# A change to a kernel

A Trainium2 kernel in raw Bass. Each change is traced through the code before it is run; then its result is given, and at the end why.

## The inputs

From the reference program:

~~~python
D_MODEL = 1024
BATCH = 1
SEQ = 256
DEPTH = 1
GRID_W = 64
CTX_LEN = 256
EPS = 1e-6
RET_HEADS = 4
RET_QK_DIM = 128
RET_V_DIM = 256
RET_QK_WIDTH = RET_HEADS * RET_QK_DIM
RET_V_WIDTH = RET_HEADS * RET_V_DIM
RET_CHUNK = 128
ROPE_BASE = 10000.0
HY_WIDTH = 512
HY_SHORT = 3
HY_POS_DIM = 33
HY_BANDS = (HY_POS_DIM - 1) // 2
HY_FFN = 64
HY_DECAY_TARGET = 1e-2
HY_FAST_PCT = 0.3
HY_SLOW_PCT = 1.5
N_GROUPS = 4
EXPERTS_PER_GROUP = 8
N_EXPERTS = N_GROUPS * EXPERTS_PER_GROUP
TOP_K = 2
EXPERT_HIDDEN = 512
MOE_BLOCK = 128
IN_WIDTH = 2 * RET_QK_WIDTH + 2 * RET_V_WIDTH + 3 * HY_WIDTH + 2 * D_MODEL
IN_SPLITS = (RET_QK_WIDTH, 2 * RET_QK_WIDTH, 2 * RET_QK_WIDTH + RET_V_WIDTH, 2 * RET_QK_WIDTH + 2 * RET_V_WIDTH, 2 * RET_QK_WIDTH + 2 * RET_V_WIDTH + 3 * HY_WIDTH, 2 * RET_QK_WIDTH + 2 * RET_V_WIDTH + 3 * HY_WIDTH + D_MODEL)
DEPTH_2 = 2
GROUP_W = D_MODEL // N_GROUPS
HEAD_DIM = 64
N_HEADS = GROUP_W // HEAD_DIM
NA_WIN_ROWS = 8
NA_WIN_COLS = 16
def setup_inputs(seed=0):
    out = dict(first_inputs(seed))
    for name, value in second_inputs(seed + 1).items():
        if name != "x":
            out[name + "_2"] = value
    return out
def setup_inputs(seed=0):
    import zlib
    import numpy as np
    out = dict(_drawn_inputs(seed))
    spreads = {}
    factors = {'norm1_g': 3.118,
     'norm2_g': 2.702,
     'b_in': 4.908,
     'hy_conv_b': 6.227,
     'hy_ffn_b1': 8.0,
     'hy_ffn_freq': 7.681,
     'hy_ffn_b2': 8.0,
     'router_group_b': 8.0,
     'router_expert_b': 7.102,
     'norm1_g_2': 8.0,
     'norm2_g_2': 4.669,
     'na_rpb_2': 59.807,
     'sgu_ln_g_2': 8.0,
     'sgu_ln_b_2': 8.0,
     'sgu_b_2': 8.0,
     'diff_lq1_2': 8.0,
     'diff_lk1_2': 8.0,
     'diff_lq2_2': 8.0,
     'diff_lk2_2': 8.0,
     'diff_subln_g_2': 64.0,
     'final_g_2': 9.064}
    for name, (base, spread) in spreads.items():
        noise = np.random.default_rng([zlib.crc32(name.encode()), seed]).standard_normal(out[name].shape)
        drawn = base * np.exp(spread * noise) if base else spread * noise
        out[name] = jnp.asarray(drawn.astype(out[name].dtype))
    for name, factor in factors.items():
        out[name] = (out[name] * factor).astype(out[name].dtype)
    return out
~~~

## The kernel

This version passes the check below. Parts that the changes do not touch are left out, as marked.

~~~python
from contextlib import ExitStack, contextmanager
import math
import numpy as np
import concourse.bass as bass
from concourse import mybir
F32 = mybir.dt.float32
ALU = mybir.AluOpType
ACT = mybir.ActivationFunctionType
AX_X = mybir.AxisListType.X
P = 128
D = 1024
DT = D // P
# ... lines 13 to 16 left out
HEADS = 4
# ... lines 18 to 21 left out
HY = 512
HYT = HY // P
HY_POS = 33
HY_FFN = 64
# ... lines 26 to 33 left out
IN_W = 2 * QK_W + 2 * V_W + 3 * HY + 2 * D
LAYERS = 2
# ... lines 36 to 39 left out
D_FF = 4 * D
# ... lines 41 to 43 left out
NCOLS = 512
# ... lines 45 to 55 left out
def offsets(table):
    out, at = {}, 0
    for name, n in table:
        out[name] = (at, n)
        at += n
    return out, at
def build(nc, a, out):
    ctx = ExitStack()
    with ctx:
# ... lines 65 to 68 left out
        bank = [ctx.enter_context(nc.psum_tensor(f"bank{i}", [P, 512], F32)) for i in range(8)]
        def wide(name, j, *layer, n=NCOLS):
            w = a[name]
            for i in layer:
                w = w[i]
            return w[j].rearrange("p (k n) -> p k n", n=n)
        chunks = []
        def plan(name, views):
            first = len(chunks)
            chunks.extend(views)
            at[name] = (first, len(views))
        at = {}
        def plan_both(name, views, beside, after):
            at[name], at[name + "_beside"] = [], []
            rest = list(beside)
            for i, v in enumerate(views):
                at[name].append(len(chunks))
                chunks.append(v)
                for _ in range(after[i]):
                    at[name + "_beside"].append(len(chunks))
                    chunks.append(rest.pop(0))
            assert not rest
        ADA0 = 4
        PAIRS = FT // 2
        LATE_CHUNKS = range(5, 12)
        ROW_CHUNKS = [(1, j) for j in range(4)] + [(0, j) for j in range(3)] + [(None, j) for j in range(8)]
        def features_first(name, j):
            return a[name][j].rearrange("p (i k) -> p i k", k=D)
        plan("ada", [wide("ada_w", j) for j in range(ADA0)])
        IN_CHUNKS = [0, 1, 4, 5, 2, 3, 6, 7, 8, 9, 10, 11, 12]
# ... lines 99 to 110 stand in the diff
            return wide("w_ff2_2", i, l, n=P)[:, h * FT // 2:(h + 1) * FT // 2, :]
        plan_both("ada2_router", [wide("ada_w_2", 8, 0)], in2_views[0][0:2], [2])
# ... lines 113 to 119 left out
        ctx_views.update({divmod(CTX_OUT // 2 + j, 2): wide("w_out_2", j, 0, n=GW) for j in range(4)})
        ff_at = [(g, b) for g in range(CTX_FF, CTX_END) for b in range(3 if g in CTX_THREE else 2)][0:32]
        ctx_views.update({ff_at[j]: wide("w_ff1_2", j, 0, n=GW) for j in range(16)})
        ctx_views.update({ff_at[16 + 2 * j + b]: ff2_half(0, j, b) for j in range(8) for b in range(2)})
        KV_SECTIONS = (2, 3)
        ctx_views.update({(CTX_END - 1, b): in2_views[1][s] for b, s in enumerate(KV_SECTIONS)})
# ... lines 126 to 129 left out
        ctx_chunk = {(-1, b): at["ada2_router_beside"][b] for b in range(2)}
# ... lines 131 to 150 left out
        in_tmp = {expert_chunk[0, 0, 3, k]: 4 * k for k in range(2)}
# ... lines 152 to 156 left out
        plan("ada2_tail", [wide("ada_w_2", 4, 1)])
        for l in range(LAYERS):
            in_chunk.append({})
            for _, section in IN_ORDER[l]:
# ... lines 161 to 163 left out
            plan_both(f"out2_{l}", [wide("w_out_2", j, l, n=GW) for j in range(4)], [], [0] * 4)
            late = [features_first("ada_wT_2_1", j) for j in LATE_CHUNKS]
            beside = [late[0:4], late[5:7]][l]
            plan_both(f"ff1_{l}", [wide("w_ff1_2", j, l, n=GW) for j in range(16)], beside,
                      [int(j % 4 == 1 and j // 4 < len(beside)) for j in range(16)])
            beside = [late[4:5], []][l]
            plan_both(f"ff2_{l}", [a["w_ff2_pairs"][l, j].rearrange("p (u m) -> p u m", u=2) for j in range(PAIRS)], beside,
# ... lines 171 to 173 left out
        for c, v in enumerate(chunks):
            if c in in_tmp:
# ... lines 176 to 191 left out
        freed = {}
        settled = set()
        issued = [0]
        def chunk_tile(c, cols):
            n = chunks[c].shape[1] * chunks[c].shape[2]
            if c in in_tmp:
                return tmp[:, in_tmp[c]:in_tmp[c] + 4, :].rearrange("p a c -> p (a c)").rearrange("p (k n) -> p k n", n=cols)
            return ring[:, slot_of[c] * SLOT:slot_of[c] * SLOT + n].rearrange("p (k n) -> p k n", n=cols)
        def wait_chunk(pe, c):
            if c in in_tmp:
                pe.wait_ge(S("tmp_loaded"), 32)
                return
            pe.wait_ge(slot_loaded[slot_of[c]], 16 * load_no[c])
        def load_ahead(sp, last, upto=None):
            while issued[0] < (len(chunks) if upto is None else upto):
                c = issued[0]
                if c in in_tmp:
                    sp.wait_ge(S("moe_gather"), 1)
                    sp.dma_start(chunk_tile(c, chunks[c].shape[2]), chunks[c]).then_inc(S("tmp_loaded"), 16)
                    issued[0] += 1
                    continue
                if before_it[c] and before_it[c][-1] > last:
                    break
                for b in before_it[c]:
                    if b not in settled:
                        sp.wait_ge(*freed[b])
                sp.dma_start(chunk_tile(c, chunks[c].shape[2]), chunks[c]).then_inc(slot_loaded[slot_of[c]], 16)
                issued[0] += 1
# ... lines 220 to 224 left out
        def S(name):
            if name not in sems:
                if spare:
                    sems[name] = spare.pop()
                else:
                    sems[name] = sem(f"signal{made[0]}")
                    made[0] += 1
                counts[name] = 0
            return sems[name]
        @contextmanager
        def stage():
            with nc.Block() as block:
                if retired:
                    @block.gpsimd
                    def _(pool):
# ... lines 240 to 242 left out
            settled.update(freed)
# ... lines 244 to 276 left out
        mods = [sb(f"mod{i}", [P, 48, 2]) for i in range(1 + LAYERS)]
# ... lines 278 to 288 left out
        class Modulations:
# ... lines 290 to 296 left out
            def pe(self, pe, c, turns=True):
                chunk, _, pair = self.jobs[c]
                wait_chunk(pe, chunk)
                w = chunk_tile(chunk, NCOLS)
                if c >= self.depth:
                    pe.wait_ge(S(self.parted), c - self.depth + 1)
                for k in range(DT):
                    for j in range(4):
                        mm = pe.matmul(self.sum_bank(c)[32 * j:32 * j + 32, 0:P], cond_pair[:, pair, k, :],
                                       w[:, k, j * P:(j + 1) * P], start=k == 0, stop=k == DT - 1)
                mm.then_inc(S(self.chunk), 1)
                freed[chunk] = (S(self.chunk), c + 1)
                if c >= 1 and turns:
                    self.turn(pe, c - 1)
                if c == len(self.jobs) - 1 and turns:
                    self.turn(pe, c)
            def turn(self, pe, c):
                pe.wait_ge(S(self.parted), c + 1)
                if c >= self.depth:
                    pe.wait_ge(S(self.added), c - self.depth + 1)
                pe.transpose(self.turned[c % self.depth][:, 0:P], self.part[c % self.depth][:, 0:P], self.ident)\
                    .then_inc(S(self.turns), 1)
            def act(self, act, c):
                act.wait_ge(S(self.chunk), c + 1)
                if c >= self.depth:
                    act.wait_ge(S(self.turns), c - self.depth + 1)
                nc.scalar.copy(self.part[c % self.depth][:, 0:P], self.sum_bank(c)[:, 0:P]).then_inc(S(self.parted), 1)
            def dve(self, dve, c):
                for n in ([c - 1] if c >= 1 else []) + ([c] if c == len(self.jobs) - 1 else []):
                    self.pairs(dve, n)
            def pairs(self, dve, n):
                dve.wait_ge(S(self.turns), n + 1)
                pairs = self.turned[n % self.depth][:, 0:P].rearrange("p (j c) -> p j c", j=4)[:, :, 0:2]
                nc.vector.tensor_copy(self.jobs[n][1], pairs).then_inc(S(self.added), 1)
# ... lines 331 to 351 left out
        with ExitStack() as b1:
            rows = sb("rows", [P, n_rows], b1)
# ... lines 354 to 370 left out
            HR = sb("HR", [P, 2, HY], mid)
            HS = sb("HS", [P, 2, HY], mid)
# ... lines 373 to 375 left out
            with ExitStack() as br:
# ... lines 377 to 380 left out
                with ExitStack() as qkv:
# ... lines 382 to 388 left out
                    turns = scratch[0:HY_FFN, 2 * T:3 * T]
# ... lines 390 to 441 left out
                    cond_rows = {0: row_of(tmp[:, 6:8, :]), 2: row_of(gates[:, 12:16, :]), 3: row_of(tmp[:, 0:2, :])}
# ... lines 443 to 454 left out
                    def weigh(dve, s):
# ... lines 456 to 462 left out
                        nc.vector.scalar_tensor_tensor(out=w if m == len(conds) - 1 else products_out, in0=w, scalar=1.0,
                                                       in1=cond_rows[conds[m]], op0=ALU.mult, op1=ALU.mult,
                                                       accum_out=mod[:, first + i, m:m + 1]).then_inc(S("weighed"), 1)
# ... lines 466 to 475 left out
                    def short_conv(dve, n):
# ... lines 477 to 483 left out
                        dve.wait_ge(S("in_evac_v"), sum(e == "v" for e, _ in evac))
# ... lines 485 to 494 left out
                    with stage() as block:
# ... lines 496 to 498 left out
                        def _(pe):
# ... lines 500 to 562 left out
                        def _(sp):
# ... lines 564 to 582 left out
                        def _(dve):
                            do = in_turn(dve, "dve_order")
                            def quarter_sum(squares, loaded, count, added):
                                dve.wait_ge(S(loaded), count)
# ... lines 587 to 624 left out
                                all_of(dve, *[nc.vector.tensor_scalar(D_of(h), two_tiles(E1("after")), log_g[:, h:h + 1], None,
                                                                      ALU.mult) for h in range(HEADS)])
# ... lines 627 to 671 left out
                            for part, op in enumerate((ALU.add, ALU.subtract)):
# ... lines 673 to 675 left out
                            for i, (e, f) in enumerate(evac):
# ... lines 677 to 681 left out
                                if i == N_KEYS + TT:
                                    butterfly(dve, (HR, HS), [bank[5], bank[7]], "hy_even", "hy_spec", "hy_spec_out")
# ... lines 684 to 686 left out
                                if i == N_KEYS + TT:
                                    dve.wait_ge(S("cond_rows"), 3)
# ... lines 689 to 691 left out
                            add_ada_bias(mods[0], 4 * ADA0, 48, col("ada_b", 4 * ADA0, 48 - 4 * ADA0), 1)
                            add_ada_bias(mods[1], 36, 48, col("ada_b_2", 36, 12))
                            add_ada_bias(mods[2], 0, 16, col("ada_b_2", 48, 16))
                        @block.scalar
                        def _(act):
# ... lines 697 to 702 left out
                            def root(b, part, summed, done):
                                act.wait_ge(S(summed), 1)
                                nc.scalar.activation(rstd[:, part], b[:, 0:T], ACT.Sqrt, bias=eps[:, 0:1], scale=1.0 / D)\
# ... lines 706 to 712 left out
                            act.dma_start(row("decay"), a["rows"][:, QK_W + V_W:].to_broadcast([P, 2 * HEADS]))\
# ... lines 714 to 718 left out
                            act.dma_start(router_b[:, :], a["router_rows"].to_broadcast([P, GROUPS + EXPERTS]))\
# ... lines 720 to 722 left out
                            for pair in range(2):
                                i = nc.scalar.activation(cond_pair[:, pair, :, 0:2], conds[:, :, 2 * pair:2 * pair + 2], ACT.Silu)
# ... lines 725 to 745 left out
                            for i, (e, f) in enumerate(evac):
# ... lines 747 to 757 left out
                                if i == N_KEYS:
                                    for j, H in enumerate((HR, HS)):
# ... lines 760 to 765 left out
                                if i == N_KEYS + 1:
                                    act.wait_ge(S("cond_rows_loaded"), 48)
                                    for m in (0, 2, 3):
                                        nc.scalar.activation(cond_rows[m], cond_rows[m], ACT.Silu).then_inc(S("cond_rows"), 1)
# ... lines 770 to 777 left out
                    z = hyT[:, HYT:2 * HYT, 1:T + 1]
                    x0 = hyT[:, 2 * HYT:3 * HYT, 1:T + 1]
                    zt = rows[:, 0:2 * HY].rearrange("p (t c) -> p t c", t=TT)
                    ZR = V[:, TT, :].rearrange("p (f c) -> p f c", f=2)
                    ZS = V[:, TT + 1, :].rearrange("p (f c) -> p f c", f=2)
                    cross = Dm[:, 0:HEADS, :].rearrange("p (f b) t -> p f (b t)", f=2)
# ... lines 784 to 793 stand in the diff
                                pe.wait_ge(S("ret_sq"), h + 1)
                                for m in range(2):
                                    mm = pe.matmul(bank[4 + h % 2][:, 0:T], ones[:, :], ret_sq[:, h, m * T:(m + 1) * T],
                                                   start=m == 0, stop=m == 1)
                                mm.then_inc(S("ret_sum"), 1)
                            for n, src in enumerate((qT, kT)):
# ... lines 800 to 803 left out
                            for t in range(TT):
                                for n in range(HYT):
# ... lines 806 to 821 left out
                            for j, table in enumerate(("dft_c", "dft_s")):
# ... lines 823 to 825 left out
                            for h in range(HEADS):
                                if h < 2:
                                    pe.wait_ge(S("state_out"), 2 * HEADS - 1 + h)
                                else:
                                    pe.wait_ge(S("scores_out"), h - 1)
                                for t in range(TT):
                                    mm = pe.matmul(bank[4 + h % 2][:, t * T:(t + 1) * T], kT[:, h, t * P:(t + 1) * P],
# ... lines 833 to 839 stand in the diff
                                pe.wait_ge(S("scores_out"), h + 1)
                                for m in range(2):
                                    dst = bank[h][:, m * T:(m + 1) * T]
                                    vs = h * VD + m * P
                                    for t in range(TT):
                                        pe.matmul(dst, V[:, t, vs:vs + P], SD[:, TT * h + t, :], start=t == 0, stop=False)
                                    pe.matmul(dst, ST[:, h, m * P:(m + 1) * P], qF[:, h, :], start=False, stop=False)
                                    mm = pe.matmul(dst, ST[:, HEADS + h, m * P:(m + 1) * P], qB[:, h, :], start=False, stop=True)
                                mm.then_inc(S("ret"), 1)
                                if h >= 1:
# ... lines 850 to 888 stand in the diff
                                    mm = pe.matmul(bank[i % 4][:, 0:T], w[:, k, (i % 4) * P:(i % 4 + 1) * P], oT[:, k, :],
                                                   start=k == 0, stop=k == DT - 1)
                                mm.then_inc(S("mix_tile"), 1)
# ... lines 892 to 898 stand in the diff
                                w = chunk_tile(c, NCOLS)
                                for k in range(DT):
# ... lines 901 to 905 left out
                                if i % 4 == 3:
                                    freed[c] = (S("out_tile"), i + 1)
                                if i == 3:
# ... lines 909 to 924 stand in the diff
                            load_ahead(sp, at["ada2_router"][0], min(in_tmp))
                        @block.vector
                        def _(dve):
                            do = in_turn(dve, "dve_order")
                            tt, stt = nc.vector.tensor_tensor, nc.vector.scalar_tensor_tensor
                            def add_out(i):
                                dve.wait_ge(S("out_tile"), i + 1)
                                stt(out=xT[:, i, :], in0=bank[i % 4][:, 0:T], scalar=mods[0][:, 16 + i, 0:1], in1=xT[:, i, :],
# ... lines 933 to 948 left out
                            bc = lambda r: r.rearrange("p (a t) -> p a t", a=1).to_broadcast([P, 2, T])
                            for n, src in enumerate((qT, kT)):
# ... lines 951 to 958 left out
                            for d, dst in enumerate((qF, qB)):
# ... lines 960 to 963 left out
                            for h in range(HEADS):
                                dve.wait_ge(S("scores"), h + 1)
# ... lines 966 to 972 stand in the diff
                            all_of(dve, tt(HS[:, :, :], ZR, HS[:, :, :], ALU.mult))
                            all_of(dve, tt(ZR, ZR, HR[:, :, :], ALU.mult), tt(ZS, ZS, HR[:, :, :], ALU.mult))
                            all_of(dve, tt(ZR, ZR, cross, ALU.subtract), tt(HS[:, :, :], HS[:, :, :], ZS, ALU.add))
                            for e, op in enumerate((ALU.add, ALU.subtract)):
                                tt(cross[:, e, :], ZR[:, 0, :], ZR[:, 1, :], op).then_inc(S("y_spec"), 1)
                                tt(ZS[:, 1 - e, :], HS[:, 0, :], HS[:, 1, :], op).then_inc(S("y_spec"), 1)
                            def read_out(h):
                                r = ret_r[:, h, :]
                                dve.wait_ge(S("ret_root"), h + 1)
                                all_of(dve, nc.vector.reciprocal(r, r))
                                src, g = of_head(h), gT[:, 2 * h:2 * h + 2, :]
                                all_of(dve, tt(src, src, bc(r), ALU.mult))
# ... lines 985 to 991 stand in the diff
                                all_of(dve, stt(out=by_token, in0=by_token, scalar=col("skip", n),
# ... lines 993 to 1007 stand in the diff
                            gain_of(mods[0], 32, col("norm2_g", 0, 8), 0)
                            for i in range(DT):
                                dve.wait_ge(S("mix_tile"), DT + i + 1)
# ... lines 1011 to 1019 stand in the diff
                                    dve.wait_ge(S("ctx_sq_added"), j)
                                tt(tmp[:, 0:m, xs], tmp[:, 0:m, xs], tmp[:, m:2 * m, xs], ALU.add)\
                                    .then_inc(S("ctx_sq_added"), 1)
# ... lines 1023 to 1028 stand in the diff
                                if k % 2 == 0:
                                    add_out(4 + k // 2)
                                    if k <= 4:
                                        add_square(3 + k // 2)
                                if k == 7:
# ... lines 1034 to 1040 stand in the diff
                            act.dma_start(router_e, a["router_e"]).then_inc(S("router_loaded"), 16)
                            for d, (dst, table) in enumerate(((qF, "to_here"), (qB, "to_end"))):
                                for h in range(HEADS):
# ... lines 1044 to 1054 left out
                                nc.scalar.copy(ST[:, n, :], bank[4 + n % 2][:, 0:VD]).then_inc(S("state_out"), 1)
                            ada.act(act, 1)
                            for j, Z in enumerate((ZR, ZS)):
# ... lines 1058 to 1064 stand in the diff
                                    act.wait_ge(S("scores_out"), HEADS)
                                nc.scalar.activation(ret_r[:, h, :], bank[4 + h % 2][:, 0:T], ACT.Sqrt, bias=eps[:, 0:1],
                                                     scale=1.0 / VD).then_inc(S("ret_root"), 1)
                            for h in range(HEADS):
# ... lines 1069 to 1072 left out
                                nc.scalar.copy(src, bank[h][:, :].rearrange("p (a t) -> p a t", a=2)).then_inc(S("ret_out"), 1)
                                act.wait_ge(S("ret_out"), h + 1)
                                nc.scalar.activation(ret_sq[:, h, :].rearrange("p (a t) -> p a t", a=2), src, ACT.Square)\
# ... lines 1076 to 1085 stand in the diff
                                    .then_inc(S("ctx_sq"), 1)
                            for i in range(4):
                                act.wait_ge(S("out_added"), i + 1)
                                nc.scalar.activation(tmp[:, i, cs], xT[:, i, :], ACT.Square).then_inc(S("x_sq"), 1)
                            act.wait_ge(S("ctx_sum"), 1)
                            nc.scalar.activation(rstd[:, cs], bank[4][:, 0:T], ACT.Sqrt, bias=eps[:, 0:1], scale=1.0 / D)\
                                .then_inc(S("ctx_root"), 1)
                            for k in range(DT):
                                act.wait_ge(S("ctx_unit"), k + 1)
                                nc.scalar.activation(hT[:, k, cs], hT[:, k, cs], ACT.Identity, bias=mods[1][:, k, 1:2])
                                if k % 2 == 1:
# ... lines 1097 to 1103 stand in the diff
        with ExitStack() as b2:
            c2 = sb("c2", [P, n_c2], b2)
            sgu_b = sb("sgu_b", [P, LAYERS, 2, P], b2)
# ... lines 1107 to 1166 left out
            def ctx_tile(pe, i, products, part=0, parts=1):
# ... lines 1168 to 1170 left out
                for n, (w, x) in enumerate(products):
# ... lines 1172 to 1183 left out
            def ctx_pe(pe, g, i):
# ... lines 1185 to 1188 left out
                if g < CTX_IN + 4:
                    n = 4 * (g + 1) + i
                    if n < OUT_TILE:
                        w = chunk_tile(c, GW)
# ... lines 1193 to 1201 left out
                        if i % 2 == 1:
                            freed[c] = (K("tile"), n + 1)
# ... lines 1204 to 1227 left out
                elif 0 <= 4 * g + i - CTX_OUT < DT:
                    n = 4 * g + i - CTX_OUT
                    w = chunk_tile(c, GW)
# ... lines 1231 to 1238 left out
                    if i % 2 == 1:
                        freed[c] = (K("tile"), OUT_TILE + n + 1)
                elif 0 <= ff_step(g, i) < 32:
                    n = ff_step(g, i)
                    w = chunk_tile(c, GW)
# ... lines 1244 to 1246 left out
                    if i % 2 == 1:
                        freed[c] = (K("tile"), FF1_TILE + n + 1)
                elif ff_step(g, i) >= 32:
                    n, part = divmod(ff_step(g, i) - 32, 4)
                    w = chunk_tile(c, P)
# ... lines 1252 to 1255 left out
                    if part == 1:
                        mm.then_inc(K("ff2_half"), 1)
                        freed[c] = (K("ff2_half"), n + 1)
                    if part == 3:
                        freed[c] = (K("tile"), FF2_TILE + n + 1)
                elif g == KV_GROUP:
                    w = chunk_tile(c, GW)
# ... lines 1263 to 1379 left out
            def attend_pe(pe, s):
# ... lines 1381 to 1408 left out
                if 2 <= s < UNITS + 2:
# ... lines 1410 to 1420 left out
                    mm.then_inc(K("turn"), 1)
# ... lines 1422 to 1441 left out
            def attend_act(act, s):
                if s < UNITS:
                    if s >= 2:
                        act.wait_ge(K("turn"), s - 1)
                    for m in range(2):
                        act.wait_ge(K("max"), 2 * s + m + 1)
                        nc.scalar.activation(prob[s % 2][:, m, :], score_bank(s, m), ACT.Exp,
                                             scale=-1.0, bias=stat[:, s % 2, 0, m:m + 1],
                                             accum_out=stat[:, s % 2, 1, m:m + 1]).then_inc(K("exp"), 1)
# ... lines 1451 to 1455 left out
                if 2 <= s < UNITS + 2:
                    kind, h, t = unit(s - 2)
                    act.wait_ge(K("turn"), s - 1)
# ... lines 1459 to 1529 left out
            with ExitStack() as s:
# ... lines 1531 to 1572 left out
                with stage() as block:
                    @block.tensor
                    def _(pe):
# ... lines 1576 to 1600 left out
                        def turn(q):
                            pe.wait_ge(S("moe_hid"), q + 1)
                            for h in range(HT):
                                mm = pe.transpose(up[0][:, h * NS:(h + 1) * NS], hid[:, h * P:(h + 1) * P], ident)
                            mm.then_inc(S("moe_turn"), 1)
# ... lines 1606 to 1757 left out
                    def _(sp):
                        sp.dma_start(rows2[:, :], a["rows2"].to_broadcast([P, n_rows2])).then_inc(K("tables"), 16)
                        sp.dma_start(c2[:, :], a["const2"]).then_inc(K("tables"), 16)
                        for h in range(2):
                            sp.dma_start(sgu_b[h * HD:(h + 1) * HD, :, :, :],
                                         a["sgu_b"][h:h + 1].to_broadcast([HD, LAYERS, 2, P])).then_inc(K("tables"), 16)
# ... lines 1764 to 1766 left out
                    def _(act):
                        def rows(q):
# ... lines 1769 to 1793 left out
                        with if_over(act):
                            with act.Fori(0, QUADS) as q:
                                with act.Fori(0, QUAD) as x:
                                    with act.Fori(0, HT) as h:
# ... lines 1798 to 1807 left out
                                        nc.scalar.activation(silu, bank[5][:, 0:T], ACT.Silu).then_inc(S("over_act"), 1)
                        rows(0)
                        for q in range(QUADS + 1):
# ... lines 1811 to 1825 left out
                            nc.scalar.activation(hid[:, :], up[0][:, :], ACT.Silu).then_inc(S("moe_silu"), 1)
# ... lines 1827 to 1853 left out
                    def _(dve):
                        def rows(q):
# ... lines 1856 to 2136 left out
            with stage() as block:
# ... lines 2138 to 2140 left out
                def _(pe):
# ... lines 2142 to 2166 left out
                    def attend(l, s):
# ... lines 2168 to 2208 left out
                        if 2 <= s < UNITS + 2:
# ... lines 2210 to 2213 left out
                            for m in range(2 if unit_x(u)[0] == "na" else 1):
# ... lines 2215 to 2219 left out
                                mm.then_inc(S("turn"), 1)
# ... lines 2221 to 2301 left out
                    def turn(l, c, added, first, tokens, which=range(4)):
                        pe.wait_ge(S("ff2_added"), ADDS * l + added)
                        for i in which:
                            mm = pe.transpose(turned_bank(first + i)[:, tokens:tokens + P], c[:, i * P:(i + 1) * P], ident)
                        return mm
                    def up_couple(l, p):
                        wait_chunk(pe, at[f"ff1_{l}"][p])
# ... lines 2309 to 2324 left out
                    def feed_forward(l):
# ... lines 2326 to 2364 left out
                        for name in SEVEN[:-1]:
# ... lines 2366 to 2370 left out
                            if name == "S1T1":
                                turn(l, C11, 5, 0, 0).then_inc(S("ff2_turned"), 1)
# ... lines 2373 to 2379 left out
                        turn(l, C12, 8, 4, 0, (0, 1)).then_inc(S("ff2_turned"), 1)
                        turn(l, C12, 9, 4, 0, (2, 3)).then_inc(S("ff2_turned"), 1)
# ... lines 2382 to 2401 left out
                def _(sp):
# ... lines 2403 to 2408 left out
                    sp.dma_start(cond_row[:, :], a["cond_rows"][2:3, :].to_broadcast([P, D])).then_inc(S("cond_row_loaded"), 16)
# ... lines 2410 to 2416 left out
                def _(act):
# ... lines 2418 to 2435 left out
                    def attend(l, s):
# ... lines 2437 to 2442 left out
                        if s < UNITS:
                            if s >= 2:
                                act.wait_ge(S("turn"), TURNS * l + turned(s - 2))
                            for m in range(2):
                                act.wait_ge(S("max"), 2 * UNITS * l + 2 * s + m + 1)
                                nc.scalar.activation(prob_x[s % 2][:, m, :], att_bank(s, m)[:, :], ACT.Exp, scale=-1.0,
                                                     bias=stat_x[:, s % 2, 0, m:m + 1],
                                                     accum_out=stat_x[:, s % 2, 1, m:m + 1]).then_inc(S("exp"), 1)
                        if 2 <= s < UNITS + 2:
                            u = s - 2
                            kind, h, t = unit_x(u)
                            for m in range(2 if kind == "na" else 1):
                                act.wait_ge(S("turn"), TURNS * l + (turned(u - 1) if u else 0) + m + 1)
# ... lines 2456 to 2461 left out
                    def root(count):
                        act.wait_ge(S("norm_sum"), count)
                        nc.scalar.activation(rstd[:, xs], sum_bank(count - 1), ACT.Sqrt, bias=eps[:, 0:1], scale=1.0 / D)\
                            .then_inc(S("root"), 1)
                    def shifted(mod, sh, count):
                        for k in range(DT):
                            act.wait_ge(S("scaled"), count + k + 1)
# ... lines 2469 to 2480 left out
                    for l in range(LAYERS):
                        mod = mods[1 + l]
                        for n in range(len(TILES[l])):
                            in_evac(l, n)
                            if l == 0 and n == 3:
                                act.wait_ge(S("cond_row_loaded"), 16)
                                nc.scalar.activation(cond_row[:, :], cond_row[:, :], ACT.Silu).then_inc(S("cond_row"), 1)
# ... lines 2488 to 2530 left out
                def _(dve):
# ... lines 2532 to 2611 left out
                    def sums(l, j):
# ... lines 2613 to 2616 left out
                        wait_chunk(dve, at[f"ff2_{l}"][j])
# ... lines 2618 to 2644 left out
                    def up_summed(l, p):
                        q = up_quarters(l, p)
                        before = UP_SUMS * (coupled(l, p) - 1)
                        wait_chunk(dve, at[f"ff1_{l}"][p])
# ... lines 2649 to 2700 left out
                    def late_weigh(s):
# ... lines 2702 to 2708 left out
                        stt(out=w, in0=w, scalar=1.0, in1=cond_row[:, :], op0=ALU.mult, op1=ALU.mult,
                            accum_out=mods[2][:, 4 * LATE_CHUNKS[n] + i, 0:1]).then_inc(S("late_weighed"), 1)
# ... lines 2711 to 2723 left out
                    for l in range(LAYERS):
# ... lines 2725 to 2745 left out
                        gain_of(mods[1 + l], 32, col("norm2_g_2", 8 * l, 8))
                        all_of(dve, nc.vector.tensor_copy(x_raw[:, :, T:T + 1], mods[1 + l][:, 24:32, 0:1]))
# ... lines 2748 to 2777 left out
                        for j in range(2, PAIRS):
# ... lines 2779 to 2783 left out
                            if j == 10:
                                lo, hi = ((16, 4 * LATE_CHUNKS[0] + LATE_SECOND), (4 * LATE_CHUNKS[0] + LATE_SECOND, 48))[l]
                                dve.wait_ge(S("late_weighed"), (LATE_SECOND, len(late_steps))[l])
                                all_of(dve, add_ada_bias(mods[2], lo, hi, col("ada_b_2", 48 + lo, hi - lo), 1))
                        combine(l)
                        if l == 0:
                            gain_of(mods[2], 8, col("norm1_g_2", 8, 8))
# ... lines 2791 to 2862 left out
def rows_first(w):
    return w.T.reshape(-1, 4, P, D).transpose(0, 2, 1, 3).reshape(-1, P, 4 * D)
# ... lines 2865 to 2867 left out
def kernel(**inputs):
# ... lines 2869 to 2891 left out
    arrays = {
        "xT": tokens_last(x["x"]), "ctxT": tokens_last(x["ctx"]),
        "conds": np.stack([v.reshape(DT, P).T for v in (x["c"], x["c_ctx"], x["c_2"], x["c_ctx_2"])], -1),
        "cols": np.concatenate([column(g[n]) for n, _ in COLS], 1),
        "rows": np.concatenate([r[n].reshape(1, -1) for n, _ in ROWS], 1),
        "rows2": np.concatenate([r2[n].reshape(1, -1) for n, _ in ROWS2], 1), "ctx2T": tokens_last(x["ctx_2"]),
# ... lines 2898 to 2903 stand in the diff
        "hy_vec": np.stack([x["hy_ffn_b1"][0], x["hy_ffn_freq"][0], x["hy_ffn_b2"][0]], -1),
        "router_g": x["router_group_w"][0].reshape(DT, P, -1).transpose(1, 0, 2),
        "router_e": x["router_expert_w"][0].reshape(DT, P, -1).transpose(1, 0, 2),
        "rpb": rpb, "sgu_b": sgu_b, "sgu_wT": x["sgu_w_2"].transpose(3, 0, 1, 2),
        "ada_w": tiles(x["ada_w"][0][:, 0:2 * D], NCOLS), "w_in": tiles(x["w_in"][0], NCOLS), "ret_w_o": tiles(x["ret_w_o"][0], NCOLS),
        "hy_w_o": tiles(x["hy_w_o"][0], D), "w_out": tiles(x["w_out"][0], NCOLS),
        "expert_w1": up_pieces(x["expert_w1"][0]), "expert_w3": up_pieces(x["expert_w3"][0]),
        "expert_w2": x["expert_w2"][0].reshape(QUADS, QUAD, HT, P, 2, D // 2).transpose(0, 2, 4, 3, 1, 5)
                     .reshape(QUADS, 2 * HT, P, SLOT),
        "ada_w_2": tiles(x["ada_w_2"], NCOLS), "w_in_2": tiles(x["w_in_2"], GW),
        "w_out_2": tiles(x["w_out_2"], GW), "w_ff1_2": tiles(x["w_ff1_2"], GW), "w_ff2_2": tiles(x["w_ff2_2"], P),
        "w_ff2_pairs": x["w_ff2_2"].reshape(LAYERS, 2, FT // 2, P, D).transpose(0, 2, 3, 1, 4).reshape(LAYERS, FT // 2, P, 2 * D),
# ... lines 2916 to 2922 left out
    return np.ascontiguousarray(got.transpose(1, 0, 2).reshape(D, T).T).reshape(1, T, D)
~~~

## The check

Each version is built for the chip and then run in the instruction-level simulator with its race detector on. The run must end, and the outputs must be finite and agree with the reference within bounds. A version can fail by a data race, a semaphore race, a deadlock, NaN or inf, wrong values, a read of memory that it has not written, or a refusal by the build. The simulator fills memory that was never written with NaN and refuses most reads of bytes that still belong to an earlier tile.

## Change 1, to the kernel above

~~~diff
--- before.py
+++ after.py
@@ -99,12 +99,12 @@
         plan_both("in", [wide("w_in", j) for j in IN_CHUNKS],
                   [features_first(("ada_wT_2_0", "ada_wT_2_1", "ada_wT")[-1 if l is None else l], j) for l, j in ROW_CHUNKS],
                   [0, 0, 1, 2, 2, 1, 2, 1, 1, 1, 2, 1, 1])
-        plan_both("ada2_mix", [wide("ada_w_2", j, 0) for j in range(6)], [], [0] * 6)
-        plan("hy_o", [wide("hy_w_o", 0, n=D)])
-        plan_both("ada2_late", [wide("ada_w_2", j, 0) for j in range(6, 8)], [], [0] * 2)
-        at["ada2_mix"] += at["ada2_late"]
-        plan("ret_o", [wide("ret_w_o", j) for j in range(2)])
-        plan("out", [wide("w_out", j) for j in range(2)])
+        MIX_PRODUCTS, MIX_ROWS = range(4), range(4, 8)
+        plan("ada2_mix", [wide("ada_w_2", j, 0) for j in MIX_PRODUCTS])
+        mix_rows = [features_first("ada_wT_2_m", j - MIX_ROWS[0]) for j in MIX_ROWS]
+        plan_both("hy_o", [wide("hy_w_o", 0, n=D)], mix_rows[0:1], [1])
+        plan_both("ret_o", [wide("ret_w_o", j) for j in range(2)], mix_rows[1:3], [1, 1])
+        plan_both("out", [wide("w_out", j) for j in range(2)], mix_rows[3:4], [1, 0])
         SECTIONS = D_IN // GW
         in2_views = [[wide("w_in_2", j, l, n=GW) for j in range(SECTIONS)] for l in range(LAYERS)]
         def ff2_half(l, i, h):
@@ -784,10 +784,36 @@
                     mixed = hT[:, :, xs]
                     of_head = lambda h: (qT if h < 2 else kT)[:, 2 * (h % 2):2 * (h % 2) + 2, :]
                     ada = Modulations([(c, mods[1][:, 4 * n:4 * n + 4, :], 1)
-                                       for n, c in enumerate(at["ada2_mix"] + at["ada2_router"][0:1])],
+                                       for n, c in [(j, at["ada2_mix"][0] + j) for j in MIX_PRODUCTS]
+                                       + [(8, at["ada2_router"][0])]],
                                       bank[6:7], bank[7:8], [rows[:, 2 * HY:2 * HY + 512]], ident)
                     MIX = 2 * DT
+                    LAST = len(ada.jobs) - 1
+                    mix_rows_at = at["hy_o_beside"] + at["ret_o_beside"] + at["out_beside"]
+                    mix_steps = [(n, i, m) for n in range(len(MIX_ROWS)) for i in range(4) for m in range(2)]
+                    mix_cond = [HR[:, :, :].rearrange("p a c -> p (a c)"), HS[:, :, :].rearrange("p a c -> p (a c)")]
+                    mix_products = rows[:, 0:D]
+                    def mix_weigh(dve, count):
+                        for s in range(mix_weighed[0], mix_weighed[0] + count):
+                            n, i, m = mix_steps[s]
+                            if s < 2:
+                                dve.wait_ge(S("mix_cond"), m + 1)
+                            if i == m == 0:
+                                wait_chunk(dve, mix_rows_at[n])
+                            if s >= 2:
+                                dve.wait_ge(S("mix_weighed"), s - 1)
+                            w = chunk_tile(mix_rows_at[n], D)[:, i, :]
+                            nc.vector.scalar_tensor_tensor(out=(mix_products, w)[m], in0=w, scalar=1.0, in1=mix_cond[m],
+                                                           op0=ALU.mult, op1=ALU.mult,
+                                                           accum_out=mods[1][:, 4 * MIX_ROWS[n] + i, m:m + 1])\
+                                .then_inc(S("mix_weighed"), 1)
+                        mix_weighed[0] += count
+                    mix_weighed = [0]
+                    MIX_STEPS = [0, 0, 1, 1, 0, 0, 1, 1] + [2, 2, 2, 2, 2, 2, 2, 2] + [1, 1, 1, 1, 1, 1, 1, 1]
+                    assert sum(MIX_STEPS) + 4 == len(mix_steps)
                     with stage() as block:
+                        for s, (n, _, _) in enumerate(mix_steps):
+                            freed[mix_rows_at[n]] = (S("mix_weighed"), s + 1)
                         @block.tensor
                         def _(pe):
                             def ret_sum(h):
@@ -833,7 +859,6 @@
                                                    qT[:, h, :], start=True, stop=True)
                                 mm.then_inc(S("scores"), 1)
                             ada.pe(pe, 2)
-                            ada.pe(pe, 3)
                             pe.wait_ge(S("z_spec_out"), 4)
                             pe.wait_ge(S("q_decayed"), 8)
                             for h in range(HEADS):
@@ -850,39 +875,38 @@
                                     if h - 1 >= 2:
                                         pe.wait_ge(S("ret_root"), h - 2)
                                     ret_sum(h - 1)
-                            ada.pe(pe, 4)
-                            pe.wait_ge(S("ret_root"), 2)
-                            ret_sum(HEADS - 1)
                             pe.wait_ge(S("y_spec"), 4)
-                            pe.wait_ge(S("ret_out"), HEADS)
                             for n in range(HYT):
+                                pe.wait_ge(S("ret_out"), n + 1)
                                 for t in range(TT):
                                     for j, (Y, table) in enumerate(((cross, "inv_c"), (ZS, "inv_s"))):
                                         mm = pe.matmul(bank[n][:, t * P:(t + 1) * P], Y[:, t, n * P:(n + 1) * P],
                                                        C1(table, t * P, P), start=j == 0, stop=j == 1)
                                 mm.then_inc(S("hy_y"), 1)
-                            ada.pe(pe, 5)
+                            pe.wait_ge(S("ret_root"), 2)
+                            ret_sum(HEADS - 1)
+                            ada.pe(pe, 3, turns=False)
+                            ada.turn(pe, 2)
                             wait_chunk(pe, at["hy_o"][0])
                             w = chunk_tile(at["hy_o"][0], D)
-                            pe.wait_ge(S("hy_out"), HYT)
                             for i in range(DT):
                                 if i >= 4:
                                     pe.wait_ge(S("mix_out"), i - 3)
+                                if i == 2:
+                                    ada.turn(pe, 3)
                                 for k in range(HYT):
+                                    if i == 0:
+                                        pe.wait_ge(S("hy_out"), k + 1)
                                     mm = pe.matmul(bank[i % 4][:, 0:T], w[:, k, i * P:(i + 1) * P], hyo[:, k, :],
                                                    start=k == 0, stop=k == HYT - 1)
                                 mm.then_inc(S("mix_tile"), 1)
                             freed[at["hy_o"][0]] = (S("mix_tile"), DT)
-                            ada.pe(pe, 6)
-                            ada.pe(pe, 7)
                             for i in range(DT):
-                                c = at["ret_o"][0] + i // 4
+                                c = at["ret_o"][i // 4]
                                 if i % 4 == 0:
                                     wait_chunk(pe, c)
                                 pe.wait_ge(S("mix_out"), DT + i - 3)
                                 w = chunk_tile(c, NCOLS)
-                                if i == 2:
-                                    ada.turn(pe, 7)
                                 for k in range(DT):
                                     if i == 0 and k % 2 == 0:
                                         pe.wait_ge(S("ret_ready"), k // 2 + 1)
@@ -892,7 +916,7 @@
                                 if i % 4 == 3:
                                     freed[c] = (S("mix_tile"), DT + i + 1)
                             for i in range(DT):
-                                c = at["out"][0] + i // 4
+                                c = at["out"][i // 4]
                                 if i % 4 == 0:
                                     wait_chunk(pe, c)
                                 pe.wait_ge(*((S("mix_out"), MIX - 3 + i) if i < 4 else (S("out_added"), i - 3)))
@@ -909,16 +933,21 @@
                                     pe.wait_ge(S("ctx_sq_added"), 3)
                                     pe.matmul(bank[4][:, 0:T], ones[:, :], tmp[:, 0, xs], start=True, stop=True)\
                                         .then_inc(S("ctx_sum"), 1)
-                            ada.pe(pe, 8, turns=False)
+                            ada.pe(pe, LAST, turns=False)
                             pe.wait_ge(S("x_sq_added"), DT - 2)
                             pe.matmul(bank[5][:, 0:T], ones[:, :], tmp[:, DT - 2, cs], start=True, stop=False)
                             pe.wait_ge(S("x_sq"), DT)
                             pe.matmul(bank[5][:, 0:T], ones[:, :], tmp[:, DT - 1, cs], start=False, stop=True)\
                                 .then_inc(S("x_sum"), 1)
-                            ada.turn(pe, 8)
+                            ada.turn(pe, LAST)
                             pe.wait_ge(S("router_loaded"), 32)
                         @block.sync
                         def _(sp):
+                            load_ahead(sp, at["ada2_mix"][0] + 2, min(in_tmp))
+                            sp.wait_ge(S("y_spec"), 4)
+                            for m in range(2):
+                                sp.dma_start(mix_cond[m], a["cond_rows"][2 + m:3 + m, :].to_broadcast([P, D]))\
+                                    .then_inc(S("mix_cond_loaded"), 16)
                             load_ahead(sp, at["ret_o"][0], min(in_tmp))
                             sp.wait_ge(S("mix_tile"), MIX)
                             sp.dma_start(cT[:, :, :], a["ctx2T"]).then_inc(S("ctx_loaded"), 16)
@@ -966,7 +995,6 @@
                                 tt(SD[:, TT * h:TT * h + TT, :], bank[4 + h % 2][:, :].rearrange("p (a t) -> p a t", a=TT),
                                    Dm[:, TT * h:TT * h + TT, :], ALU.mult).then_inc(S("scores_out"), 1)
                             ada.dve(dve, 2)
-                            ada.dve(dve, 3)
                             dve.wait_ge(S("z_spec_out"), 4)
                             dve.wait_ge(S("scores_out"), HEADS)
                             all_of(dve, tt(cross, ZS, HS[:, :, :], ALU.mult))
@@ -985,7 +1013,6 @@
                                 tt(g, src, g, ALU.mult).then_inc(S("ret_ready"), 1)
                             read_out(0)
                             read_out(1)
-                            ada.dve(dve, 4)
                             for n in range(HYT):
                                 dve.wait_ge(S("hy_y"), n + 1)
                                 by_token = z[:, n, :].rearrange("p (u e) -> p u e", e=2)
@@ -993,15 +1020,17 @@
                                                 in1=bank[n][:, 0:T].rearrange("p (e u) -> p u e", e=2),
                                                 op0=ALU.mult, op1=ALU.add))
                                 tt(hyo[:, n, :], z[:, n, :], x0[:, n, :], ALU.mult).then_inc(S("hy_out"), 1)
-                            ada.dve(dve, 5)
                             for i in range(DT):
                                 dve.wait_ge(S("mix_tile"), i + 1)
                                 tt(gates[:, DT + i, :], bank[i % 4][:, 0:T], gates[:, DT + i, :], ALU.mult)\
                                     .then_inc(S("mix_out"), 1)
+                                if i == 0:
+                                    ada.pairs(dve, 2)
                                 if i in (1, 4):
                                     read_out(2 + i // 4)
-                            ada.dve(dve, 6)
-                            ada.dve(dve, 7)
+                                if i == 3:
+                                    ada.pairs(dve, 3)
+                                mix_weigh(dve, MIX_STEPS[i])
                             dve.wait_ge(S("ada_added"), 4)
                             do(add_ada_bias(mods[1], 0, 16, col("ada_b_2", 0, 16)))
                             gain_of(mods[1], 8, col("norm1_g_2", 0, 8), 1)
@@ -1011,9 +1040,10 @@
                                 tt(gates[:, i, :], bank[i % 4][:, 0:T], gates[:, i, :], ALU.mult).then_inc(S("mix_out"), 1)
                                 dve.wait_ge(S("mix_out"), DT + i + 1)
                                 tt(mixed[:, i, :], gates[:, i, :], gates[:, DT + i, :], ALU.add).then_inc(S("mixed"), 1)
+                                mix_weigh(dve, MIX_STEPS[DT + i])
                             add_out(0)
+                            mix_weigh(dve, 2)
                             add_out(1)
-                            ada.pairs(dve, 7)
                             dve.wait_ge(S("ctx_sq"), 2)
                             for j, m in enumerate((4, 2, 1)):
                                 if j:
@@ -1023,6 +1053,7 @@
                             for i in range(2, 4):
                                 add_out(i)
                                 add_square(i - 1)
+                                mix_weigh(dve, 1)
                             dve.wait_ge(S("ctx_root"), 1)
                             do(nc.vector.reciprocal(rstd[:, cs], rstd[:, cs]))
                             for k in range(DT):
@@ -1034,7 +1065,8 @@
                                     add_square(6)
                                 stt(out=hT[:, k, cs], in0=cT[:, k, :], scalar=gain[:, k, 1:2], in1=rstd[:, cs],
                                     op0=ALU.mult, op1=ALU.mult).then_inc(S("ctx_unit"), 1)
-                            ada.pairs(dve, 8)
+                                mix_weigh(dve, MIX_STEPS[MIX + k])
+                            ada.pairs(dve, LAST)
                         @block.scalar
                         def _(act):
                             act.dma_start(router_g[:, :, :], a["router_g"]).then_inc(S("router_loaded"), 16)
@@ -1058,7 +1090,6 @@
                                 act.wait_ge(S("z_spec"), 2 * j + 1)
                                 nc.scalar.copy(Z[:, 0, :], bank[2 * j][:, :]).then_inc(S("z_even"), 1)
                             ada.act(act, 2)
-                            ada.act(act, 3)
                             def root(h):
                                 act.wait_ge(S("ret_sum"), h + 1)
                                 if h == 0:
@@ -1076,10 +1107,11 @@
                                     .then_inc(S("ret_sq"), 1)
                                 if h >= 1:
                                     root(h - 1)
-                            ada.act(act, 4)
                             root(HEADS - 1)
-                            for n in range(5, 8):
-                                ada.act(act, n)
+                            ada.act(act, 3)
+                            act.wait_ge(S("mix_cond_loaded"), 32)
+                            for m in range(2):
+                                nc.scalar.activation(mix_cond[m], mix_cond[m], ACT.Silu).then_inc(S("mix_cond"), 1)
                             act.wait_ge(S("ctx_loaded"), 16)
                             for h in range(2):
                                 nc.scalar.activation(tmp[:, 4 * h:4 * h + 4, xs], cT[:, 4 * h:4 * h + 4, :], ACT.Square)\
@@ -1097,7 +1129,7 @@
                                     i = 4 + k // 2
                                     act.wait_ge(S("out_added"), i + 1)
                                     nc.scalar.activation(tmp[:, i, cs], xT[:, i, :], ACT.Square).then_inc(S("x_sq"), 1)
-                            ada.act(act, 8)
+                            ada.act(act, LAST)
                             act.wait_ge(S("x_sum"), 1)
                             nc.scalar.activation(rstd[:, xs], bank[5][:, 0:T], ACT.Sqrt, bias=eps[:, 0:1], scale=1.0 / D)
             mid.close()
@@ -2898,6 +2930,7 @@
         "router_rows": np.concatenate([x["router_expert_b"], x["router_group_b"]], 1).reshape(1, -1),
         "cond_rows": np.concatenate([x[n].reshape(1, D) for n in ("c", "c_ctx", "c_2", "c_ctx_2")], 0),
         "ada_wT": rows_first(x["ada_w"][0][:, 2 * D:]), "ada_wT_2_0": rows_first(x["ada_w_2"][0][:, 9 * NCOLS:]),
+        "ada_wT_2_m": rows_first(x["ada_w_2"][0][:, 4 * NCOLS:8 * NCOLS]),
         "ada_wT_2_1": rows_first(x["ada_w_2"][1]),
         "base": base, "const1": const1, "early": early, "const2": const2, "feats": feats,
         "hy_w1": x["hy_ffn_w1"][0], "hy_w2": x["hy_ffn_w2"][0], "hy_w3": x["hy_ffn_w3"][0],
~~~

### Trace

1. Hunks in order.
- Plans: the eight column chunks of `ada2_mix` become four, plus four feature-major chunks placed beside `hy_o`, `ret_o` and `out`. `at["ada2_mix"]` becomes a tuple.
- Definitions: five jobs, `LAST` = 4, `mix_cond` on HR and HS, `mix_products` on `rows[:, 0:1024]`, `mix_weigh`, and preset `freed` entries.
- PE: job 3 moves, jobs 4 to 7 go, `ret_sum(3)` follows the inverse DFT, and the waits on `ret_out` and `hy_out` become finer. `at["ret_o"]` and `at["out"]` are now indexed as lists.
- sync: an early `load_ahead`, a wait on `y_spec`, and two broadcast DMAs.
- vector: `pairs(2)`, `pairs(3)` and the weigh steps.
- scalar: `act(3)` after the last root, then two Silu.
- host: `ada_wT_2_m`.

2. Chunk count and positions. Before: 6+1+2+2+2 = 13. Now, counted from `ada2_mix`: products 0–3, hy_o 4, row0 5, ret_o0 6, row1 7, ret_o1 8, row2 9, out0 10, row3 11, out1 12. That is 13 again, so the router chunk stays at 13. Each view holds 4096 elements per partition, as `wide` does (8×512). The `after` lists [1], [1,1] and [1,0] consume all four, so `assert not rest` holds.

3. Do row chunks carry the right features? The host slice takes columns 2048 to 4095. `rows_first` turns its transpose into (4, 4, 128, 1024), then (4, P, 4·D). Chunk n, piece i, partition p holds feature 2048 + (4n+i)·128 + p. The target column is `4 * MIX_ROWS[n] + i` = 16+4n+i, which is the same feature. Conditions: `cond_rows` 2 and 3 are c_2 and c_ctx_2, and pair 1 of the product path uses `conds[:, :, 2:4]`, the same two in the same order. Both get Silu.

4. Step counts. MIX_STEPS sums to 4+16+8 = 28. The extra calls are 2, 1 and 1, so 32 steps match 4·4·2. Index `MIX + k` ends at 23, in range. Job 4 targets columns 32..35, and columns 0..15 come from jobs 0..3, so no modulation column is missed.

5. Turn chain with depth 1, values by hand. `pe(2)` needs parted≥2 and then does turn 1. DVE `dve(2)` does `pairs(1)`, added = 2. `pe(3, turns=False)` needs parted≥3, given by `act(2)`. `turn(2)` needs parted≥3 and added≥2, and gives turns = 3. `act(3)` needs chunk≥4 and turns≥3, so `part` is not overwritten early. `pairs(2)` runs at DVE i=0 after mix_tile 1, giving added 3. PE at i=2 `turn(3)` needs parted≥4 and added≥3, and tile 0 was issued beforehand, so there is no cycle. `pairs(3)` at DVE i=3 needs mix_tile 4; PE issues tile 3 after turn 3. Tiles i≥4 need mix_out i-3, incremented earlier in DVE order. LAST: parted≥4, `act` turns≥4, `turn(4)` parted≥5 and added≥4, `pairs(4)` turns≥5. All met. The wait `ada_added` ≥4 for the bias comes after `pairs(3)`.

6. PSUM banks. Can the inverse DFT hit a bank the scalar engine still reads? Tile n writes bank n after `ret_out` ≥ n+1, the increment on the copy out of bank n. Bank 0 for hy_o tile 0: the first matmul waits `hy_out` ≥1, and DVE's read of bank 0 finished inside `all_of` before that increment. Tile 1 is issued only after k=3 waited for 4, so banks 1 to 3 are drained. `ret_sum(3)` writes bank 5 after ret_root≥2, which is the root that read bank 5.

7. Does moving `ret_sum(3)` close a cycle? It waits ret_sq≥4, and scalar produces that after the head 3 copy. `root(2)` needs `ret_sum(2)`, in PE's ret loop. `root(3)` follows. DVE `read_out(2)` sits at i=1 and `read_out(3)` at i=4, both after roots scalar can give. PE's ret_o loop waits ret_ready up to 4, and DVE reaches that in its first loop. DVE's hy_y loop does not need root 3. No cycle. What `ret_sq` and `hyo` lie on is left out, so whether hyo writes could overlap a still-needed `ret_sq` cannot be read here.

8. HR and HS as DMA targets. DVE's last reads are the two `tt` on HS with `y_spec`, and the HR reads ended in an earlier `all_of`. sync waits `y_spec` ≥4, and four increments exist, so every one has completed. Both DMAs share one semaphore, but scalar waits for 32, the full total; the DMA page warns only about intermediate values. Silu runs in place, each incrementing `mix_cond`; steps 0 and 1 wait for 1 and 2.

9. `mix_products` overlies `zt`. PE's transform reads of zt precede `z_spec_out`, and DVE waited for 4 of those long before step 0. The transposer's part buffer begins at column 1024, just past the product's end at 1023.

10. Inside `mix_weigh`. Step 2 rewrites products and waits mix_weighed≥1, so step 0 is done. Step 1 overwrites piece 0 in place while step 0 read it: a write after an earlier read in DVE's strict FIFO. The Vector page's stale case is read-after-write, absent here: step 1 does not need what step 0 wrote. The page says nothing on a write after a read, so this pair is only likely to be accepted. Step 17 waits for 16 and writes piece 0 of row2 against step 16's read, the same shape. Step 31 waits for 30. Operands are all SBUF, [P,1024] with a [P,1] accumulator, full partitions, so the same start quadrant.

11. Ring loads. `freed` for row n is mix_weighed 8, 16, 24, 32. The preset precedes the sync trace, and `settled.update` stands after the block, so waits are still issued in this stage. The first call frees up to position 2, needing `ada` chunk≥3, which PE gives before `y_spec`. The ring depth is left out; with a depth R of at least 3, positions 3 to 5 are issued by the end of that call. The second call has `last` = 6: it may wait on row0 (8 steps, done after DVE second-loop i=1) and ret_o0 (mix_tile 12). Before mix_tile 16, PE needs position 8, and DVE needs position 9 at second-loop i=6 (step 16); predecessors are at most 6. The final call waits for mix_weighed 24 and 32 only for chunks R later. Row3 is first needed at k=0 and the router chunk at LAST. Nothing PE or DVE needs waits on its own release, provided R is at least 3.

12. cT loads after mix_tile 16 while HR and HS are still live. Its placement is left out, but it needs 2048 elements per partition, and HR and HS are separate 1024-element tensors, so it is not one of them alone. Indexing: `at["ada2_mix"][0]` works on the tuple, and the lists are used as lists. A use of these names in hidden lines cannot be judged.

13. Weighing. No printed line yields a fault; counts, columns, bank hand-offs and semaphore totals agree. The riskiest new access is the broadcast DMA into HR and HS, closed by `sp.wait_ge(S("y_spec"), 4)`. Residual risk lies in the unseen aliasing of `ret_sq`, `hyo` and `cT`, and in ring depth. The forecast is a pass.

Verdict before the run: it passes the check (chance of passing: 80 in 100).

### Result

The version failed with a data race.

~~~text
PsumBankConflict: PSUM bank conflict (core 0): PE WRITE(bank4) and the earlier DVE READ(bank4) both use PSUM bank 4, partitions 0-31, and nothing orders them: the earlier instruction is DVE instruction #292 and engine PE is only synchronized with DVE instructions through #291.
Prior Instruction I-2159 : DVE TensorTensor wait:S[signal66]>=3 out=[dt.float32@hT_set+2304:[[4096, 128], [512, 2], [1, 256]]] in=[dt.float32@bank4_set:[[512, 128], [1, 512]], dt.float32@Dm_set+1024:[[2048, 128], [1, 512]]] op=AluOpType.mult  update:S[signal67]++1
Current Instruction I-1701 :  PE Matmult wait:S[signal72]>=1 out=[dt.float32@bank4_set:[[512, 128], [1, 256]]] in=[dt.float32@tmp_set:[[4096, 128], [1, 256]], dt.float32@ones_set:[[128, 128], [1, 128]]] start_tensor_calc=True stop_tensor_calc=False tile_size=(128, 128) tile_position=(0, 0) 
~~~

## Trying a fix

The DVE line waits for `scores` 3 and reads `Dm` at +1024, so it is head 2's scores product out of bank 4, the third `scores_out`. The PE line writes columns 0 to 255 of bank 4 from `tmp` and `ones` with `start`: `ret_sum(0)`, issued in head 1. Head 1 has waited only for `scores_out` 2, DVE #291. Previously `ada.pe(pe, 3)` stood before the loop, and its `turn(2)` waited for `ada_added` 2, which DVE gives in `ada.dve(dve, 2)`, after all four products. The change moved that job away. PE must see product 3 before `ret_sum(0)` and, by the same slip on bank 5, product 4 before `ret_sum(1)`. A wait directly before `ret_sum(h - 1)` names exactly that bank's reader and leaves the moved job alone.

~~~diff
--- before.py
+++ after.py
@@ -875,4 +875,5 @@
                                     if h - 1 >= 2:
                                         pe.wait_ge(S("ret_root"), h - 2)
+                                    pe.wait_ge(S("scores_out"), min(h + 2, HEADS))
                                     ret_sum(h - 1)
                             pe.wait_ge(S("y_spec"), 4)
~~~

Heads 1, 2 and 3 now wait for `scores_out` 3, 4 and 4, so both banks are drained of scores before a sum enters. All four score matmuls precede this loop on PE, and the DVE products need nothing from it, so no cycle arises; the total stays four. Other orderings that the moved job supplied, the placement of `ret_sq` and `hyo`, and the ring depth remain partly unseen and could show a second fault. Chance of passing: 77 in 100.

The patched version passed the check.

The pass confirms that PE lacked the order behind the score products; the bank 5 wait was not tested alone, and the patched version was not run on a chip. The patch cures the fault and keeps the change whole. It gives up only the overlap of `ret_sum(0)` with product 3 and of `ret_sum(1)` with product 4, and on a shared bank that overlap was the fault itself. At h = 3 the new wait repeats the count of 4 already met. One wait for `HEADS` beside `pe.wait_ge(S("q_decayed"), 8)` would also serve, holding head 0 too.

## Why change 1 failed

The rule is on the PSUM page of the Trainium skill: a PE write and a vector read of one bank and quadrant must be ordered, since the hardware does not arbitrate. Before the change that order was a side effect of a wait in the Modulations chain, so no line beside `ret_sum` stated it. The remaining `ada.pe(pe, 2)` needs only `added` ≥ 1. A chip could report `PSUM_COLLISION` or give head 2 wrong scores if the two overlap (not run).

The trace in hindsight. Step 5 worked out that `turn(2)` needs "parted≥3 and added≥2", but used the chain's values only to look for a cycle or an early overwrite of `part`. It never asked what the `added` ≥ 2 wait had ordered at its old place, before the head loop. Step 6 checked banks 0 to 3 and, for `ret_sum(3)`, the root that read bank 5. It did not visit `ret_sum(0)` or `ret_sum(1)`, whose own lines had not moved, so their hand-off from the score multiplies was assumed. Step 7 tested the order of the waits for a deadlock, and left open only where `ret_sq` and `hyo` lie.

The false step is step 13: "No printed line yields a fault" and the claim that bank hand-offs agree are both wrong. The fault lay in printed lines, not in the unseen aliasing or ring depth where that step placed the residual risk; the patched version passed with those untouched.

To carry over. When a change moves or removes a block on one engine, list each wait inside it and the earlier work on the other engine that its count proved finished, then recheck every later access on that engine to memory which that work read or wrote, SBUF bytes as well as PSUM banks, up to the next wait that covers it, including lines that did not change.
